# A change to a kernel

A Trainium2 kernel in raw Bass. Each change is traced through the code before it is run; then its result is given, and at the end why.

## The inputs

From the reference program:

~~~python
D_MODEL = 1024
BATCH = 1
SEQ = 512
DEPTH = 1
CTX_LEN = 256
GRID_W = 64
D_MIX = D_MODEL
D_CONV = D_MIX // 2
D_RWKV = D_MIX - D_CONV
RWKV_HEAD = 64
RWKV_HEADS = D_RWKV // RWKV_HEAD
W_LORA = 64
A_LORA = 64
G_LORA = 128
N_DIR = 2
D_FF = ((8 * D_MODEL // 3 + 127) // 128) * 128
PROJ = 3 * D_CONV + 3 * D_RWKV + W_LORA + A_LORA + G_LORA
RMS_EPS = 1e-6
GN_EPS = 64e-5
DECAY_SCALE = math.exp(-0.5)
MIX_WIDTH = D_MODEL
HG_HEADS = 4
HG_DK = 128
HG_DV = 128
HG_KEY_WIDTH = HG_HEADS * HG_DK
HG_VAL_WIDTH = HG_HEADS * HG_DV
HG_CHUNK = 64
ATT_HEADS = 8
ATT_KV_HEADS = 2
ATT_GROUP = ATT_HEADS // ATT_KV_HEADS
ATT_HD = 64
ATT_Q_WIDTH = ATT_HEADS * ATT_HD
ATT_KV_WIDTH = ATT_KV_HEADS * ATT_HD
WINDOW = 128
ATT_BLOCK = 128
HG_COLS = 2 * HG_KEY_WIDTH + 2 * HG_VAL_WIDTH
ATT_COLS = ATT_Q_WIDTH + 2 * ATT_KV_WIDTH
IN_COLS = HG_COLS + ATT_COLS
D_FF_2 = 2816
CONV_W = 3
EPS = 1e-6
_drawn_inputs = setup_inputs
def setup_inputs(seed=0):
    out = dict(first_inputs(seed))
    for name, value in second_inputs(seed + 1).items():
        if name != "x":
            out[name + "_2"] = value
    return out
def setup_inputs(seed=0):
    import zlib
    import numpy as np
    out = dict(_drawn_inputs(seed))
    spreads = {}
    factors = {'ctx': 3.706,
     'c_ctx': 8.0,
     'rw_w_up': 3.573,
     'rw_k_k': 8.0,
     'rw_k_a': 5.677,
     'rw_ln_g': 3.886,
     'rw_ln_b': 8.0,
     'ffn_conv_b': 8.0,
     'b_attn_2': 3.978,
     'hg_norm_w_2': 5.973,
     'sinks_2': 8.0,
     'norm_ffn_w_2': 3.902,
     'conv_b_2': 5.795,
     'final_norm_w_2': 2.865}
    for name, (base, spread) in spreads.items():
        noise = np.random.default_rng([zlib.crc32(name.encode()), seed]).standard_normal(out[name].shape)
        drawn = base * np.exp(spread * noise) if base else spread * noise
        out[name] = __import__('jax').numpy.asarray(drawn.astype(out[name].dtype))
    for name, factor in factors.items():
        out[name] = (out[name] * factor).astype(out[name].dtype)
    return out
~~~

## The kernel

This version passes the check below. Parts that the changes do not touch are left out, as marked.

~~~python
from contextlib import ExitStack
import numpy as np
import concourse.bass as bass
from concourse import mybir
F32 = mybir.dt.float32
F32R = mybir.dt.float32r
U32 = mybir.dt.uint32
ALU = mybir.AluOpType
ACT = mybir.ActivationFunctionType
AX = mybir.AxisListType
P = 128
D = 1024
KB = D // P
TX = 512
TC = 256
# ... lines 16 to 25 left out
L = 64
NJ = 4
NCC, NCX = TC // L, TX // L
NC = NCC + NCX
# ... lines 30 to 48 left out
for _name, _w in (("ident", P), ("ones", P), ("headones", P), ("sel", 4), ("sums", 2), ("maskw", 2 * (LEVELS - 1) * 32),
# ... lines 50 to 56 left out
def constants():
# ... lines 58 to 61 left out
    def both(a):
        return np.concatenate([a, a])
    put("ident", np.eye(P))
# ... lines 65 to 80 left out
        before, upto = (t < s, t <= s) if d == 0 else (t > s, t >= s)
        masknr.append(np.concatenate([np.where(before, -1.0, 0.0), upto], 1))
        maskkr.append(np.concatenate([before, upto], 1))
    for name, a in (("maskw", maskw), ("masky1", masky1), ("masknr", masknr), ("maskkr", maskkr)):
        put(name, both(np.stack(a, 1)))
# ... lines 86 to 131 left out
def two_blocks(nc, xT, ctxT, vec, con, band, w8, w11, lora, gup, outT):
    with ExitStack() as ctx:
# ... lines 134 to 136 left out
        def sem(*names):
            for name in names:
                s[name] = ctx.enter_context(nc.semaphore(name))
        banks = [ctx.enter_context(nc.psum_tensor(f"bank{b}", [P, 512], F32)) for b in range(8)]
# ... lines 141 to 144 left out
        mod = sb("mod", [P, 6 * KB, 2])
# ... lines 146 to 167 left out
        w_down = [overlay(f"w_down{c}", a, F32R, 2, HALF, P) for c, a in enumerate((at_ffn + n_ffn, at_w))]
# ... lines 169 to 171 left out
        def pieces(name, *at):
            return [overlay(f"{name}{c}", a, F32R, 2, KB, P) for c, a in enumerate(at)]
# ... lines 174 to 181 left out
        w_out = pieces("w_out", 0, at_kk)
# ... lines 183 to 189 left out
        w_of = {"W_IN": w_in, "W_INB": w_in, "W_INC": w_in, "W_OUT": w_out, "UP1": w_up, "W_IN2": w_in2,
                "W_OUT2": w_out2, "UP2": w_up}
        arena = sb("arena", [P, NARENA])
        class Area:
            def __init__(self, at=0, of=None):
                self.at, self.of = at, arena if of is None else of
            def take(self, *shape):
# ... lines 197 to 201 left out
                return a.rearrange(f"p ({names}) -> p {names}",
                                   **{f"d{i}": n for i, n in enumerate(shape)}) if len(shape) > 1 else a
        def vcol(name, *shape):
# ... lines 205 to 209 left out
            return a.rearrange(f"p ({names}) -> p {names}", **{f"d{i}": n for i, n in enumerate(shape)})
        def kcol(name, *shape):
# ... lines 212 to 216 left out
            return a.rearrange(f"p ({names}) -> p {names}", **{f"d{i}": n for i, n in enumerate(shape)})
        def spread(a, *shape):
            return a.unsqueeze(len(a.shape)).broadcast_to([P, *shape])
        ident, ones, headones = kcol("ident"), kcol("ones"), kcol("headones")
# ... lines 221 to 237 left out
        kT, vT, lowT = kv[:, 0:4], kv[:, 4:8], kv[:, 8]
# ... lines 239 to 244 left out
        ada_row = Area(2 * KB * P).take(4, 4 * P)
        gates = Area(staged).take(2, 2, NC, NJ, L)
        at_scan = staged + 4 * NC * NJ * L
# ... lines 248 to 253 left out
        v_tok = xa.take(NC, NJ, L)
# ... lines 255 to 257 left out
        class Scan:
            def __init__(self):
                self.S = AS.take(2, NJ, HD)
# ... lines 261 to 263 left out
            def rest(self, d):
                A = AS if d else AV
                self.ktrt = A.take(3, NJ, 2 * L)
                self.nr, self.kr = (A.take(2, NJ, 2 * L) for _ in range(2))
                self.cum = A.take(NJ, L)
                self.bh, self.kh, self.X, self.Y, self.gu = (AS.take(NJ, L) for _ in range(5))
                self.w = AS.take(NJ, 32)
                self.tok = AS.take(2, NJ, L)
                self.plast = AS.take(3, NJ)
        scans = [Scan(), Scan()]
        assert AS.at <= at_up
        for d, sc in enumerate(scans):
# ... lines 276 to 289 left out
        qh, kh, vv, g2, aq = (A5.take(4, TX) for _ in range(5))
# ... lines 291 to 315 left out
        def keys_of(i):
            return slice(0 if i else HC, 2 * HC)
        sem("x_in", "ctx_in", "vec_in", "con_in", "con_in2", "lora_in", "ada_in0", "ada_in1", "ada_in2", "slot_in0", "slot_in1")
        sem("product", "taken")
        sem("silu_c", "ada_row", "ada_turned", "mod", "squares", "square_sum", "mean_sq", "root", "root_mm", "sq_acc", "normed")
        sem("w_hi", "w_lo", "h_f", "h_hi", "act_hi", "act_lo")
        sem("silu_pad", "head_sq", "head_sum", "head_rec", "head_root", "low_tanh", "conv_ready", "presets", "rkr",
            "z_mm", "gate", "pre_mm", "pre_out")
        sem("y_mean", "y_centred", "y_root_mm", "g_sig", "gate_mm", "mixed")
        per_scan = ("cum", "pe", "einv", "kt", "rt", "bh", "kd", "kh", "nr_mm", "nr", "kr_mm", "kr", "tok_mm", "tok",
# ... lines 326 to 331 stand in the diff
            "h_o_mm", "h_o", "h_r_mm", "h_n")
        sem("a_s_mm", "a_ds", "a_p", "a_es", "a_pn", "a_v_mm", "a_v", "a_t_mm", "a_t", "a_o_mm", "a_o")
        sem("mix2", "out")
        sem("dve_step", "act_step", "pool_step")
        class Steps:
            def __init__(self, eng, name):
                self.eng, self.sem, self.n, self.per, self.i = eng, s[name], 0, 0, 0
            def do(self, ins):
                ins.then_inc(self.sem, 1)
                self.n += 1
            def last(self, but=0):
                self.eng.wait_ge(self.sem, self.n - but + self.per * self.i)
# ... lines 344 to 353 left out
        def place(d, n):
            if n < NCC:
                return n * L if d == 0 else TC - L - n * L
            return TC + (n - NCC) * L if d == 0 else TT - L - (n - NCC) * L
        def side(a, l, e):
            return a.rearrange("p (b e s) -> p b e s", e=2, s=1 << l - 1)[:, :, e, :]
# ... lines 360 to 365 stand in the diff
        st = rstd_c[:, 0:8]
        sums_a = [banks[4 + b][:, 0:1] for b in range(4)]
        sums_b = [banks[2][:, 0:1], banks[3][:, 0:1], banks[0][:, 0:1], banks[2][:, 1:2]]
        rr = rstd[:, :]
        FIRST = SLOT["W_IN"]
        TAKEN_IN = 35
        block = ctx.enter_context(nc.Block())
        @block.sync
        def _(sp):
            def load(g, i, src, at, used):
                if used is not None:
                    sp.wait_ge(s[used[0]], used[1])
                if src is w8:
# ... lines 379 to 384 left out
            def load_stage(name, src, at, begun=0):
                g = SLOT[name]
                _, n, per = next(st for st in STAGES if st[0] == name)
                for u in range(begun, min(2, n)):
                    load(g + u, 0, src, at + u, FREED[g + u - 2] if g > FIRST else None)
                if n > 3:
                    with sp.Fori(1, n // 2) as i:
                        for u in range(2):
                            by, n0 = FREED[g + u]
                            step = FREED[g + u + 2][1] - n0
                            load(g + u, i, src, at + u, (by, n0 - step + step * i))
                if n > 2 and n % 2:
                    load(g, n // 2, src, at, FREED[g + n - 3])
# ... lines 398 to 421 left out
            for n, slot in enumerate((2, 3, 0, 1, 4, 5, 10, 8, 9, 6, 7)):
# ... lines 423 to 435 left out
        def _(pe):
# ... lines 437 to 443 left out
            def ada_sums(g):
                pe.wait_ge(s["ada_row"], g + 1)
                for m in range(2 * g, 2 * g + 2):
                    last = mm(banks[3][:, 2 * m:2 * m + 2], ada_row[:, m // 4, P * (m % 4):P * (m % 4) + P], quarters,
# ... lines 448 to 456 left out
            def blocks_summed(sums, src, first, last):
                for b, to in enumerate(sums):
                    ins = mm(to, src[:, P * b:P * b + P], ones[:, 0:1], start=first, stop=last)
# ... lines 460 to 466 left out
            def root_spread(bank, at):
                for b in range(4):
                    last = mm(bank[:, P * b:P * b + P], st[:, at + b:at + b + 1].broadcast_to([P, P]), ident, start=True,
# ... lines 470 to 473 left out
            def split_product(out, w, n, hi, lo, k0, first, last, when=None):
                for k in range(n):
                    if when is not None:
                        pe.wait_ge(s[when[0]], when[1] + k + 1)
                    for m, (a, b) in enumerate(((0, lo), (1, hi), (0, hi))):
# ... lines 479 to 481 left out
            def paired_product(outs, ws, hi, lo, normed):
                for k in range(KB):
                    pe.wait_ge(s["normed"], normed + k + 1)
                    for out, w in zip(outs, ws):
                        for m, (a, b) in enumerate(((0, lo), (1, hi), (0, hi))):
# ... lines 487 to 490 left out
            def stage(name, prods, taken, normed=None, before_last=None, base=0, begun=False):
# ... lines 492 to 494 left out
                def body(i, u):
# ... lines 496 to 498 left out
                    if start and u == 0 and normed is not None:
# ... lines 500 to 502 left out
                        paired_product([banks[c][:, 0:t] for c, (_, _, t) in enumerate(prods)], w_of[name],
                                       *prods[0][1], normed)
                        return
                    for c, (blk, (hi, lo), t) in enumerate(prods):
# ... lines 507 to 571 left out
                ada_rows(ada_w[g], banks[4 + g % 4][:, 0:2 * P])
                if g > 0:
                    ada_sums(g - 1)
            ada_sums(7).then_inc(s["ada_turned"], 1)
            stage("W_IN", [(0, hx, TX), (1, hx, TX)], 0, normed=0)
            pe.wait_ge(s["taken"], 16)
            pe.wait_ge(s["normed"], 2 * KB)
# ... lines 579 to 584 stand in the diff
            def tiles(out, lhs, rhs):
# ... lines 586 to 591 stand in the diff
                    pe.wait_ge(s["pre_out"], j)
                for b in range(TT // P):
                    out = banks[7][:, P * b:P * b + P] if b < 2 else banks[6][:, P * (b - 2):P * (b - 2) + P]
                    for e, r in enumerate(HALVES):
                        last = mm(out[r], stat[:, b, 2 * j + e:2 * j + e + 1].broadcast_to([P, HD]), ident, start=True,
                                  stop=True)
                last.then_inc(s["pre_mm"], 1)
            def gate_terms(i):
                d, j = i // NJ, i % NJ
                w, a, c = banks[3 * (i % 2):3 * (i % 2) + 3]
                if i >= 2:
                    pe.wait_ge(s["gate"], i - 1)
                for k, (out, r) in enumerate(((w, HALVES[0]), (a, HALVES[1]))):
                    mm(out[:, :], up[r, d, k, j, :], lowT[r, TC:TT], start=True, stop=True)
                for k in range(2):
                    last = mm(c[:, TC * k:TC * k + TC], up[:, d, k, j, :], lowT[:, 0:TC], start=True, stop=True)
                last.then_inc(s["z_mm"], 1)
# ... lines 609 to 616 stand in the diff
                mm(banks[6 + j % 2][:, :], headones, rkr[:, j, :], start=True, stop=True).then_inc(s["pre_mm"], 1)
            pe.wait_ge(s["taken"], TAKEN_IN)
            pe.wait_ge(s["head_root"], 1)
            pe.wait_ge(s["lora_in"], 32)
            kk_spread(0)
            pe.wait_ge(s["low_tanh"], 1)
            gate_terms(0)
# ... lines 624 to 640 left out
            pe.wait_ge(s["pre_out"], 2 * NJ + NC // 2)
            pe.wait_ge(s["presets"], 8)
            def scores_b(q, d):
                sc, isx = scans[d], q >= NCC
                done("kt", d, q + 1)
                done("bh", d, q + 1)
                if isx:
                    done("rt", d, q - NCC + 1)
                done("nr", d, q)
                done("y_out", d, q - 2 - NCC + 1)
                if q > 0:
                    pe.wait_ge(s[("ada_row", "mod")[d]], (8, 1)[d] + min(q, 8))
                n = 2 * L if isx else L
                tiles(lambda j, r: bank[d][0][r, 2 * L * j:2 * L * j + n], lambda j, r: sc.bh[r, j, :],
                      lambda j, r: sc.ktrt[r, q % 3, j, 0:n]).then_inc(s[f"nr_mm{d}"], 1)
            def scores_k(q, d):
                sc = scans[d]
# ... lines 658 to 717 stand in the diff
                if l == 2:
                    done("nr", d, m + 1)
                    done("Y", d, 5 * m)
                tiles(lambda j, r: bank[d][2][r, 32 * j:32 * j + 32], lambda j, r: sc.nr[r, m % 2, j, 0:L],
                      lambda j, r: side(sc.X[r, j, :], l, d)).then_inc(s[f"nx_mm{d}"], 1)
            def dx(m, d, l):
                sc = scans[d]
# ... lines 725 to 730 left out
                if l < LEVELS:
                    last = tiles(lambda j, r: bank[d][2][r, 128 + 32 * j:160 + 32 * j], lambda j, r: turn[r, j, :],
                                 lambda j, r: sc.w[r, j, :])
                else:
                    last = tiles(lambda j, r: bank[d][2][r, 128 + 32 * j:160 + 32 * j], lambda j, r: sc.w6[r, j, :],
                                 lambda j, r: side(sc.Y[r, j, :], l, 1 - d))
                last.then_inc(s[f"dx_mm{d}"], 1)
            def ada_parts(n):
                done("nr", 0, n + 2)
# ... lines 740 to 748 left out
                                      tile_position=(0, 32 * q))
                    last.then_inc(s["product"], 1)
            def ada_select(n):
                pe.wait_ge(s["ada_row"], 8 + n + 2)
                done("nr", 1, n + 2)
                for u in range(2):
                    for c in range(2):
# ... lines 756 to 785 stand in the diff
                if ada:
                    ada_select(n)
                if inv:
# ... lines 789 to 801 stand in the diff
                    for d in both:
                        scores_b(q, d)
                if inv:
                    for d in both:
                        dx(m, d, 5)
                if prep:
                    scores_k(q, 0)
                if inv:
                    for d in both:
# ... lines 811 to 813 left out
                if inv:
                    for d in both:
                        dx(m, d, 6)
            for d in both:
# ... lines 818 to 831 left out
            for j in range(NJ):
                for b in range(4):
                    for e, r in enumerate(HALVES):
                        last = mm(banks[j][r, P * b:P * b + P], yst[:, b, j, e:e + 1].broadcast_to([P, HD]), ident,
# ... lines 836 to 852 left out
            last_block = slice(TX - P, TX)
# ... lines 854 to 869 left out
            def same_token():
                pe.wait_ge(s["taken"], 51 + 8)
                pe.wait_ge(s["keys_hg"], NH)
                k, q = flat2(kh), flat2(qh)
                for b in range(NHB):
                    for p in range(0, P, LOW):
                        at = slice(HC * b + p, HC * b + p + LOW)
# ... lines 877 to 879 left out
            def level_low(l):
# ... lines 881 to 884 left out
                for b in range(NHB):
                    for p in range(0, P, LOW):
                        at = slice(HC * b + p, HC * b + p + LOW)
# ... lines 888 to 907 left out
            def values_of(hd):
                pe.wait_ge(s["taken"], 51 + 8 + hd + 1)
                for n in range(NB):
                    last = nc.tensor.transpose(banks[4 + hd][:, HC * n:HC * n + HC], vv[:, hd, HC * n:HC * n + HC], ident)
                last.then_inc(s["h_v_mm"], 1)
            def attended_values():
                pe.wait_ge(s["taken"], 51 + 14)
                pe.wait_ge(s["h_v"], 1)
                for n in range(NB):
                    last = nc.tensor.transpose(banks[4][:, HC * n:HC * n + HC], av[:, HC * n:HC * n + HC], ident)
                last.then_inc(s["a_v_mm"], 1)
            def keys_turned(hd):
# ... lines 920 to 924 left out
                for n in range(NB):
                    last = nc.tensor.transpose(banks[2 + hd % 2][:, HC * n:HC * n + HC],
                                               Z[0][:, TX * hd + HC * n:TX * hd + HC * n + HC], ident)
                last.then_inc(s["h_k_mm"], 1)
            def state_terms2():
                pe.wait_ge(s["h_k"], NH)
                pe.wait_ge(s["h_v"], NH)
                for n in range(NB - 1):
                    for hd in range(NH):
                        at = slice(HC * n, HC * n + HC)
# ... lines 935 to 937 left out
            def outputs(hd):
# ... lines 939 to 943 left out
                for n in range(NB):
                    at = slice(HC * n, HC * n + HC)
# ... lines 946 to 957 left out
            def roots_spread(hd):
# ... lines 959 to 963 left out
                for n in range(NB):
                    q = NB * hd + n
                    last = mm(banks[hd % 2][:, HC * n:HC * n + HC], st2[:, q:q + 1].broadcast_to([P, P]), ident,
                              start=True, stop=True)
                last.then_inc(s["h_r_mm"], 1)
            def scores2(u):
# ... lines 970 to 980 left out
                for a in range(2):
                    for g, r in enumerate(HALVES):
# ... lines 983 to 986 left out
            def weights_turned(u):
# ... lines 988 to 993 left out
                for g in range(2):
                    for a in range(2):
                        for c in range(0 if u % NB else 1, 2):
                            last = nc.tensor.transpose(banks[2 + g][:, 2 * HC * a + HC * c:2 * HC * a + HC * c + HC],
                                                       pp[u % 4][:, g, a, HC * c:HC * c + HC], ident)
                last.then_inc(s["a_t_mm"], 1)
            def attended(u):
# ... lines 1001 to 1007 left out
                for a in range(2):
                    for c in range(first, 2):
                        for g, r in enumerate(HALVES):
# ... lines 1011 to 1013 left out
            def out2_begun(first, last):
                for n in range(first, last):
                    k = MIXED[n]
                    pe.wait_ge(s["normed"], 6 * KB + n + 1)
                    for c in range(2):
                        for m, (a, b) in enumerate(((0, mx_lo), (1, mx_hi), (0, mx_hi))):
# ... lines 1020 to 1103 left out
        def _(se):
# ... lines 1105 to 1109 left out
            def squares(src, to, after=None):
                for k in range(KB):
                    if after:
                        se.wait_ge(s[after[0]], after[1] + k + 1)
                    act_f(to[:, k, :], src[:, k, :], ACT.Square).then_inc(s["squares"], 1)
# ... lines 1115 to 1169 left out
            for g in range(8):
# ... lines 1171 to 1175 left out
                act_f(ada_row[:, g // 2, at:at + 2 * P], banks[4 + g % 4][:, 0:2 * P],
                      ACT.Copy).then_inc(s["ada_row"], 1)
# ... lines 1178 to 1237 left out
            def done(name, d, count):
                if count > 0:
                    se.wait_ge(s[f"{name}{d}"], count)
            def update_in(n, d, k):
                done("gu_mm", d, 2 * n + k + 1)
                act_f(scans[d].gu, four(bank[d][3], NJ * L * k, L), ACT.Copy,
                      scale=1.0 if k else -1.0).then_inc(s[f"gu{d}"], 1)
# ... lines 1245 to 1256 left out
            def tok_out(m, d):
                done("tok_mm", d, m + 1)
                done("ds_mm", d, m)
                act_f(scans[d].tok.rearrange("p k j f -> p (k j f)"), bank[d][1][:, :], ACT.Copy).then_inc(s[f"tok{d}"], 1)
# ... lines 1261 to 1264 left out
            def scores_out(q, d):
                done("nr_mm", d, q + 1)
                act_f(scans[d].nr[:, q % 2, :, 0:L], four(bank[d][0], 0, L, 2 * L), ACT.Copy,
                      scale=-1.0).then_inc(s[f"nr{d}"], 1)
            se.wait_ge(s["presets"], 8)
            for n in range(-2, NC):
# ... lines 1271 to 1277 left out
                if -1 <= n < 7:
                    se.wait_ge(s["product"], DONE[SLOT["ADA2"] + 2 * (n + 1) + 1])
                    act_f(ada_row2.rearrange("p u t -> p (u t)"), banks[0][:, 0:2 * P], ACT.Copy).then_inc(s["ada_row"], 1)
# ... lines 1281 to 1289 left out
            for d in range(2):
                se.wait_ge(s[f"y_mm{d}"], NCX)
# ... lines 1292 to 1414 left out
            def weights_out(u):
# ... lines 1416 to 1419 left out
                for g in range(2):
                    src = banks[2 + g][:, :].rearrange("p (a c t) -> p a c t", a=2, c=2)
# ... lines 1422 to 1431 left out
            def mixed_high(k, src, ready, count):
                se.wait_ge(s[ready], count)
                act_f(mx_hi[:, k, :], src, ACT.Copy).then_inc(s["h_hi"], 1)
# ... lines 1435 to 1535 left out
        def _(pool):
# ... lines 1537 to 1540 left out
            for d, sc in enumerate(scans):
                nc.gpsimd.memset(sc.S, 0.0).then_inc(s["presets"], 1)
# ... lines 1543 to 1547 left out
            def done(name, d, count):
                if count > 0:
                    pool.wait_ge(s[f"{name}{d}"], count)
# ... lines 1551 to 1615 left out
        def _(dve):
# ... lines 1617 to 1625 left out
            def token_means(to, sums, inc=None):
                norms[0] += 1
                dve.wait_ge(s["square_sum"], norms[0])
                for b, a in enumerate(sums):
# ... lines 1630 to 1634 left out
            def token_roots_twice():
# ... lines 1636 to 1640 left out
                for b, a in enumerate(sums_b):
# ... lines 1642 to 1648 left out
            def norm(to, src, r, gain):
                for k in range(KB):
                    V.scalar_tensor_tensor(to[:, k, :], src[:, k, :], gain[:, k:k + 1], r, ALU.mult,
# ... lines 1652 to 1658 left out
            def norm_split(gain, shift=None, to=hf, src=x, r=rstd[:, :], parts=(hf_hi, hf_lo)):
                for k in range(KB + 1):
                    if k < KB:
                        V.scalar_tensor_tensor(to[:, k, :], src[:, k, :], gain[:, k:k + 1], r, ALU.mult,
# ... lines 1663 to 1694 left out
            V.tensor_tensor(mod[:, 0:16, :], banks[3][:, 0:32].rearrange("p (m c) -> p m c", c=2),
                            spread(vcol("adab")[:, 0:16], 16, 2), ALU.add).then_inc(s["mod"], 1)
            dve.wait_ge(s["mod"], 1)
            for c in range(2):
                steps.do(V.scalar_tensor_tensor(gains[:, c, :], mod[:, 8:16, c], 1.0, vcol("n1"), ALU.add,
# ... lines 1700 to 1703 left out
            norm_split(gains[:, 0], mod[:, 0:8, 0], h, x, rstd[:, :], hx)
# ... lines 1705 to 1717 left out
            norm_split(gains[:, 1], mod[:, 0:8, 1], hc, ctx_sb, rstd_c[:, :], hc_)
# ... lines 1719 to 1760 left out
            for i in range(NC // 2):
                dve.wait_ge(s["pre_mm"], NJ + i + 1)
                V.tensor_copy(v_tok[:, 2 * i:2 * i + 2].rearrange("p c j f -> p (c j f)"),
                              banks[6 + i % 2][:, :]).then_inc(s["pre_out"], 1)
            for j in range(NJ):
                dve.wait_ge(s["pre_mm"], NJ + NC // 2 + j + 1)
                V.tensor_tensor(bonus[:, j, :], banks[6 + j % 2][:, :], vT[:, j, TC:TT],
                                ALU.mult).then_inc(s["pre_out"], 1)
            def done(name, d, count):
                if count > 0:
                    dve.wait_ge(s[f"{name}{d}"], count)
# ... lines 1772 to 1775 left out
            def running_sums(q, d):
                done("bh", d, q)
                done("kh", d, q)
                to, gate = flat(scans[d].cum), flat(gates[:, d, 0, place(d, q) // L])
# ... lines 1780 to 1782 left out
            def keys(q):
                for d, sc in enumerate(scans):
                    done("tok_mm", d, q)
                    steps.do(V.scalar_tensor_tensor(sc.kh, gates[:, d, 1, place(d, q) // L], -1.0,
                                                    spread(vcol("ka"), NJ, L), ALU.add, ALU.mult))
                steps.last()
                for d, sc in enumerate(scans):
                    at = place(d, q)
                    V.scalar_tensor_tensor(sc.kh, sc.kh, 1.0, kT[:, :, at:at + L], ALU.add,
                                           ALU.mult).then_inc(s[f"kd{d}"], 1)
            def w_out(m, d, l):
                sc = scans[d]
                done("nx_mm", d, 5 * m + l - 1)
                to = sc.w if l < LEVELS else sc.w6[:, :, 32 * d:32 * d + 32]
                V.tensor_tensor(to, four(bank[d][2], 0, 32), over(maskw[:, d, l - 2]), ALU.mult).then_inc(s[f"w{d}"], 1)
            def x_out(m, d, l):
                sc = scans[d]
                done("dx_mm", d, 5 * m + l - 1)
                add = bank[d][2][:, 128:256].rearrange("p (b t) -> p b t", t=1 << l - 1)
                early = sides(sc.X, l, d)
                V.tensor_tensor(early, add, early, ALU.add).then_inc(s[f"X{d}"], 1)
            def x_turned(m, d, l):
                sc = scans[d]
                done("X", d, 5 * m + l)
                if l == 2:
                    done("gu_mm", d, 2 * m)
                V.transpose(flat(sc.Y), flat(sc.X)).then_inc(s[f"Y{d}"], 1)
            def y_last(m, d):
                sc = scans[d]
# ... lines 1812 to 1815 left out
            def first_level(q, d):
                sc = scans[d]
                done("nr", d, q + 1)
                done("dx_mm", d, 5 * (q - 1) + 1)
                late = sc.Y1.rearrange("p j (b e) -> p j b e", e=2)[:, :, :, 1 - d]
                data = sc.nr[:, q % 2, :, 0:L].rearrange("p j (b e) -> p j b e", e=2)[:, :, :, 1 - d]
                V.copy_predicated(late, over(masky1[:, d]).bitcast(U32), data).then_inc(s[f"Y1{d}"], 1)
            def first_turned(q, d):
                sc = scans[d]
# ... lines 1825 to 1827 left out
            def scores_out(q, d, k):
                sc = scans[d]
                name = ("nr", "kr")[k]
                mask = (masknr, maskkr)[k][:, d]
                n = 2 * L if q >= NCC else L
                done(f"{name}_mm", d, q + 1)
                V.tensor_tensor((sc.nr, sc.kr)[k][:, q % 2, :, 0:n], four(bank[d][k], 0, n, 2 * L), over(mask[:, 0:n]),
                                ALU.mult).then_inc(s[f"{name}{d}"], 1)
            def state_out(n):
                for d, sc in enumerate(scans):
                    done("ds_mm", d, n + 1)
                    done("einv", d, n + 1)
                    steps.do(V.tensor_tensor(sc.S[:, (n + 1) % 2], four(bank[d][3], 0, L), sc.S[:, n % 2], ALU.add))
                    steps.last()
                    V.tensor_tensor(sc.S[:, (n + 1) % 2], sc.S[:, (n + 1) % 2], spread(sc.plast[:, n % 3, :], NJ, HD),
                                    ALU.mult).then_inc(s[f"S{d}"], 1)
            def second_result(n, d):
                done("y_mm", d, n - NCC + 1)
                done("y_out", 1 - d, NC - n)
                at = place(d, n) - TC
                y = y_sum[:, :, at:at + L]
                V.tensor_tensor(y, four(bank[d][0], 0, L), y, ALU.add).then_inc(s[f"y_out{d}"], 1)
            both = (0, 1)
            dve.wait_ge(s["gate"], 2 * NJ)
            dve.wait_ge(s["presets"], 8)
            for n in range(-2, NC):
                m, q = n + 1, n + 2
                inv, prep, ada = 0 <= m < NC, q < NC, -1 <= n < 7
                if inv:
                    for d in both:
                        w_out(m, d, 2)
                if prep:
                    for d in both:
                        running_sums(q, d)
                if inv:
                    for d in both:
                        x_out(m, d, 2)
                        x_turned(m, d, 2)
                if 0 <= n < NC - 1:
                    state_out(n)
                if inv:
                    for d in both:
                        w_out(m, d, 3)
                if prep:
                    keys(q)
                if ada:
                    at = 16 + 4 * (n + 1)
                    dve.wait_ge(s["ada_turned"], n + 3)
                    V.tensor_tensor(mod[:, at:at + 4, :], banks[4][:, 0:8].rearrange("p (m c) -> p m c", c=2),
                                    spread(vcol("adab")[:, at:at + 4], 4, 2), ALU.add).then_inc(s["mod"], 1)
                if inv:
                    for d in both:
                        x_out(m, d, 3)
                        x_turned(m, d, 3)
                if n >= NCC + NCX // 2:
                    for d in both:
                        second_result(n, d)
                if inv:
                    for d in both:
                        w_out(m, d, 4)
                    for d in both:
                        x_out(m, d, 4)
                        x_turned(m, d, 4)
                    for d in both:
                        w_out(m, d, 5)
                if prep and q >= NCC:
                    for d in both:
                        scores_out(q, d, 0)
                if inv:
                    for d in both:
                        x_out(m, d, 5)
                    for d in both:
                        x_turned(m, d, 5)
                if prep:
                    for d in both:
                        first_level(q, d)
                if inv:
                    for d in both:
                        w_out(m, d, 6)
                if prep:
                    for d in both:
                        first_turned(q, d)
                    scores_out(q, 0, 1)
                if inv:
                    for d in both:
# ... lines 1913 to 1940 left out
            def residual_tile(p0, p, m, bank, gate):
# ... lines 1942 to 1945 left out
                else:
                    V.scalar_tensor_tensor(xm, bank[:, :], mod[:, bass.ds(gate + m, 1), 0], xm, ALU.mult,
# ... lines 1948 to 1969 left out
            steps.do(V.scalar_tensor_tensor(gain2[:, :], mod[:, 4 * KB:5 * KB, 0], 1.0, vcol("n2"), ALU.add,
# ... lines 1971 to 1976 left out
            norm_split(gain2, mod[:, 3 * KB:4 * KB, 0], r=banks[4][:, :])
# ... lines 1978 to 2059 left out
            def forget(hd):
# ... lines 2061 to 2064 left out
                V.tensor_scalar(kh[:, hd, :], cum[:, hd, :], -1.0, 1.0, ALU.mult, ALU.add).then_inc(s["keys_hg"], 1)
# ... lines 2066 to 2084 left out
            def scale(l):
# ... lines 2086 to 2089 left out
                V.tensor_tensor(z[0], z[0], halves(flat2(kh), l)[0], ALU.mult).then_inc(s["h_z"], 1)
# ... lines 2091 to 2198 left out
            V.tensor_tensor(Z[0], Z[0], flat2(kh), ALU.mult).then_inc(s["h_z"], 1)
# ... lines 2200 to 2274 left out
    w8 = np.concatenate([ada[:16], _tiles(w_in), ada[16:], _tiles(g["w_out"][0]), _tiles(up1),
                         _tiles(w_in2), _tiles(w_out2), _tiles(up2)])
# ... lines 2277 to 2328 left out
~~~

## The check

Each version is built for the chip and then run in the instruction-level simulator with its race detector on. The run must end, and the outputs must be finite and agree with the reference within bounds. A version can fail by a data race, a semaphore race, a deadlock, NaN or inf, wrong values, a read of memory that it has not written, or a refusal by the build. The simulator fills memory that was never written with NaN and refuses most reads of bytes that still belong to an earlier tile. The race detector takes semaphore waits and drains, with what follows from them, as order. Queue order serves between TensorE's matmuls and transposes, except in the row-tile case below; on another engine it does not order a compute instruction's write after an earlier compute instruction's read, whatever the distance. It also counts as data races, when nothing orders them, two engines on one PSUM bank and 32-partition quadrant, reads included; two matmuls from different row tiles of one tiling mode into one bank and quadrant; and two Pool instructions in which different Q7 cores both read or both write the same 16 partitions, the cores being counted from each operand's start partition. A wait on an engine's compute instruction covers its earlier compute instructions. Most reads of SBUF or PSUM bytes last written under another tensor's name are refused, padding included.

## Change 1, to the kernel above

~~~diff
--- before.py
+++ after.py
@@ -326,6 +326,7 @@
                     "gu_mm", "gu", "ds_mm", "S", "y_mm", "y_out", "nx_mm", "w", "dx_mm", "X", "Y1", "Y")
         for d in range(2):
             sem(*(f"{n}{d}" for n in per_scan))
+        sem("state_half", "terms_half", "turned_half", "results_half")
         sem("pads_clean", "gate_in", "first_tap", "conv", "silu", "val_free")
         sem("masks_in", "lb", "forget", "cum_f", "cum_scan", "keys_hg", "g_silu", "pads2")
         sem("h_d", "h_e", "h_z", "h_mm", "h_s", "h_t", "h_ec", "h_qe", "h_v_mm", "h_v", "h_k_mm", "h_k", "h_ds", "h_S",
@@ -360,6 +361,7 @@
         def sides(a, l, e):
             return a.rearrange("p j (b e s) -> p (j b) e s", e=2, s=1 << l - 1)[:, :, e, :]
         HALVES = (slice(0, HD), slice(HD, P))
+        CROSSED = ((HALVES[0], HALVES[1]), (HALVES[1], HALVES[0]))
         bank = [banks[0:4], banks[4:8]]
         def four(b, at, w, of=None):
             return b[:, at:at + NJ * (of or w)].rearrange("p (j t) -> p j t", j=NJ)[:, :, 0:w]
@@ -579,6 +581,7 @@
             stage("W_INB", [(0, hx, TX), (1, hx, TX), (1, hc_, TC)], 16)
             pe.wait_ge(s["taken"], 19)
             stage("W_INC", [(0, hx, TX), (0, hc_, TC), (1, hx, TX), (1, hc_, TC)], 19, before_last=head_sums)
+            both = (0, 1)
             def done(name, d, count):
                 if count > 0:
                     pe.wait_ge(s[f"{name}{d}"], count)
@@ -586,6 +589,11 @@
                 for j in range(NJ):
                     for r in HALVES:
                         last = mm(out(j, r), lhs(j, r), rhs(j, r), start=True, stop=True)
+                return last
+            def crossed_tiles(out, lhs, rhs):
+                for j in range(NJ):
+                    for r, o in CROSSED:
+                        last = mm(out(j, o), lhs(j, r), rhs(j, r), start=True, stop=True)
                 return last
             def kk_spread(j):
                 if j:
@@ -609,8 +617,9 @@
             def values_turned(i):
                 pe.wait_ge(s["pre_out"], NJ + max(i - 1, 0))
                 for c in range(2):
-                    last = tiles(lambda j, r: banks[6 + i % 2][r, 4 * L * c + L * j:4 * L * c + L * j + L],
-                                 lambda j, r: vT[r, j, L * (2 * i + c):L * (2 * i + c) + L], lambda j, r: ident[r, r])
+                    last = crossed_tiles(lambda j, r: banks[6 + i % 2][r, 4 * L * c + L * j:4 * L * c + L * j + L],
+                                         lambda j, r: vT[r, j, L * (2 * i + c):L * (2 * i + c) + L],
+                                         lambda j, r: ident[r, r])
                 last.then_inc(s["pre_mm"], 1)
             def bonus_sum(j):
                 pe.wait_ge(s["pre_out"], NJ + NC // 2 + j - 1)
@@ -658,60 +667,102 @@
                 done("kh", d, q + 1)
                 done("tok", d, q)
                 n = 2 * L if q >= NCC else L
-                tiles(lambda j, r: bank[d][1][r, 2 * L * j:2 * L * j + n], lambda j, r: sc.kh[r, j, :],
-                      lambda j, r: sc.ktrt[r, q % 3, j, 0:n]).then_inc(s[f"kr_mm{d}"], 1)
-            def turned(m, d):
-                sc = scans[d]
-                done("kr", d, m + 1)
-                for k, src in enumerate((sc.bh, sc.kh)):
-                    last = tiles(lambda j, r: bank[d][1][r, NJ * L * k + L * j:NJ * L * k + L * j + L],
-                                 lambda j, r: src[r, j, :], lambda j, r: ident[r, r])
-                last.then_inc(s[f"tok_mm{d}"], 1)
-            def state_in(n, d):
-                sc = scans[d]
-                done("kr", d, n + 1)
-                done("S", d, n)
-                v_in = v_tok[:, place(d, n) // L]
+                crossed_tiles(lambda j, r: bank[d][1][r, 2 * L * j:2 * L * j + n], lambda j, r: sc.kh[r, j, :],
+                              lambda j, r: sc.ktrt[r, q % 3, j, 0:n]).then_inc(s[f"kr_mm{d}"], 1)
+            def turned(m, part):
+                if part == 0:
+                    for d in both:
+                        done("kr", d, m + 1)
+                else:
+                    pe.wait_ge(s["turned_half"], 2 * m + 2)
+                straight, across = part, 1 - part
                 for j in range(NJ):
-                    out = bank[d][3][:, L * j:L * j + L]
+                    at = L * j
                     for r in HALVES:
-                        mm(out[r], sc.ktrt[r, n % 3, j, 0:L], sc.S[r, n % 2, j, :], start=True, stop=False)
+                        a = mm(bank[straight][1][r, at:at + L], scans[straight].bh[r, j, :], ident[r, r], start=True,
+                               stop=True)
+                    at = NJ * L + L * j
+                    for r, o in CROSSED:
+                        b = mm(bank[across][1][o, at:at + L], scans[across].kh[r, j, :], ident[r, r], start=True,
+                               stop=True)
+                a.then_inc(s[f"tok_mm{straight}" if part else "turned_half"], 1)
+                b.then_inc(s[f"tok_mm{across}" if part else "turned_half"], 1)
+            def state_in(n, part):
+                if part == 0:
+                    for d in both:
+                        done("kr", d, n + 1)
+                        done("S", d, n)
+                else:
+                    pe.wait_ge(s["state_half"], 2 * n + 2)
+                straight, across = part, 1 - part
+                sc, other = scans[straight], scans[across]
+                v_in = v_tok[:, place(across, n) // L]
+                for j in range(NJ):
+                    at = slice(L * j, L * j + L)
                     for r in HALVES:
-                        last = mm(out[r], sc.kr[r, n % 2, j, 0:L], v_in[r, j, :], start=False, stop=True)
-                last.then_inc(s[f"gu_mm{d}"], 1)
+                        a = mm(bank[straight][3][r, at], sc.ktrt[r, n % 3, j, 0:L], sc.S[r, n % 2, j, :],
+                               start=part == 0 and j == 0, stop=part == 1 and j == NJ - 1)
+                    for r, o in CROSSED:
+                        b = mm(bank[across][3][o, at], other.kr[r, n % 2, j, 0:L], v_in[r, j, :],
+                               start=part == 0 and j == 0, stop=part == 1 and j == NJ - 1)
+                a.then_inc(s[f"gu_mm{straight}" if part else "state_half"], 1)
+                b.then_inc(s[f"gu_mm{across}" if part else "state_half"], 1)
             def updates(n, d):
                 sc = scans[d]
                 done("gu", d, 2 * n + 1)
                 done("Y", d, 5 * n + 5)
                 tiles(lambda j, r: bank[d][3][r, NJ * L + L * j:NJ * L + L * j + L], lambda j, r: sc.Y[r, j, :],
                       lambda j, r: sc.gu[r, j, :]).then_inc(s[f"gu_mm{d}"], 1)
-            def state_terms(n, d):
-                sc = scans[d]
-                done("gu", d, 2 * n + 2)
-                done("tok", d, n + 1)
-                v_in = v_tok[:, place(d, n) // L]
+            def state_terms(n, part):
+                if part == 0:
+                    for d in both:
+                        done("gu", d, 2 * n + 2)
+                        done("tok", d, n + 1)
+                else:
+                    pe.wait_ge(s["terms_half"], 2 * n + 2)
+                straight, across = part, 1 - part
+                sc, other = scans[straight], scans[across]
+                v_in = v_tok[:, place(across, n) // L]
                 for j in range(NJ):
-                    out = bank[d][3][:, L * j:L * j + L]
+                    at = slice(L * j, L * j + L)
                     for r in HALVES:
-                        mm(out[r], sc.tok[r, 0, j, :], sc.gu[r, j, :], start=True, stop=False)
+                        a = mm(bank[straight][3][r, at], sc.tok[r, 0, j, :], sc.gu[r, j, :],
+                               start=part == 0 and j == 0, stop=part == 1 and j == NJ - 1)
+                    for r, o in CROSSED:
+                        b = mm(bank[across][3][o, at], other.tok[r, 1, j, :], v_in[r, j, :],
+                               start=part == 0 and j == 0, stop=part == 1 and j == NJ - 1)
+                a.then_inc(s[f"ds_mm{straight}" if part else "terms_half"], 1)
+                b.then_inc(s[f"ds_mm{across}" if part else "terms_half"], 1)
+            def results(n, part):
+                at_half = 4 * (n - NCC) + 2 * part
+                if part == 0:
+                    for d in both:
+                        done("gu", d, 2 * n + 2)
+                        done("nr", d, min(n + 2, NC))
+                        pe.wait_ge(s[("ada_row", "mod")[d]], (8, 1)[d] + min(n + 2, 8))
+                else:
+                    pe.wait_ge(s["results_half"], at_half)
+                if part == 2:
+                    for d, sc in enumerate(scans):
+                        for j in range(NJ):
+                            for r in HALVES:
+                                last = mm(bank[d][0][r, L * j:L * j + L], sc.gu[r, j, :],
+                                          sc.nr[r, n % 2, j, L:2 * L], start=False, stop=j == NJ - 1)
+                        last.then_inc(s[f"y_mm{d}"], 1)
+                    return
+                straight, across = part, 1 - part
+                sc, other = scans[straight], scans[across]
+                v_in = v_tok[:, place(across, n) // L]
+                for j in range(NJ):
+                    at = slice(L * j, L * j + L)
                     for r in HALVES:
-                        last = mm(out[r], sc.tok[r, 1, j, :], v_in[r, j, :], start=False, stop=True)
-                last.then_inc(s[f"ds_mm{d}"], 1)
-            def results(n, d):
-                sc = scans[d]
-                done("gu", d, 2 * n + 2)
-                done("nr", d, min(n + 2, NC))
-                pe.wait_ge(s[("ada_row", "mod")[d]], (8, 1)[d] + min(n + 2, 8))
-                v_in = v_tok[:, place(d, n) // L]
-                for j in range(NJ):
-                    out = bank[d][0][:, L * j:L * j + L]
-                    for r in HALVES:
-                        mm(out[r], sc.S[r, n % 2, j, :], sc.ktrt[r, n % 3, j, L:2 * L], start=True, stop=False)
-                    for r in HALVES:
-                        mm(out[r], v_in[r, j, :], sc.kr[r, n % 2, j, L:2 * L], start=False, stop=False)
-                    for r in HALVES:
-                        last = mm(out[r], sc.gu[r, j, :], sc.nr[r, n % 2, j, L:2 * L], start=False, stop=True)
-                last.then_inc(s[f"y_mm{d}"], 1)
+                        a = mm(bank[straight][0][r, at], sc.S[r, n % 2, j, :], sc.ktrt[r, n % 3, j, L:2 * L],
+                               start=part == 0 and j == 0, stop=False)
+                    for r, o in CROSSED:
+                        b = mm(bank[across][0][o, at], v_in[r, j, :], other.kr[r, n % 2, j, L:2 * L],
+                               start=part == 0 and j == 0, stop=False)
+                a.then_inc(s["results_half"], 1)
+                b.then_inc(s["results_half"], 1)
             def nx(m, d, l):
                 sc = scans[d]
                 done("X", d, 5 * m + l - 1)
@@ -756,30 +807,32 @@
                         last = mm(banks[4][:, 4 * u + 2 * c:4 * u + 2 * c + 2], ada_row2[:, u, :], select[:, c, :],
                                   start=True, stop=True)
                 last.then_inc(s["ada_turned"], 1)
-            both = (0, 1)
             for n in range(-2, NC):
                 m, q = n + 1, n + 2
                 inv, prep, ada = 0 <= m < NC, q < NC, -1 <= n < 7
                 if n >= 0:
-                    for d in both:
-                        state_in(n, d)
+                    state_in(n, 0)
                 if inv:
                     for d in both:
                         nx(m, d, 2)
                 if n >= 0:
-                    for d in both:
-                        updates(n, d)
+                    state_in(n, 1)
                 if inv:
                     for d in both:
                         dx(m, d, 2)
                 if ada:
                     ada_parts(n)
+                if n >= 0:
+                    for d in both:
+                        updates(n, d)
+                if 0 <= m < NC - 1:
+                    turned(m, 0)
                 if 0 <= n < NC - 1:
-                    for d in both:
-                        state_terms(n, d)
+                    state_terms(n, 0)
                 if 0 <= m < NC - 1:
-                    for d in both:
-                        turned(m, d)
+                    turned(m, 1)
+                if 0 <= n < NC - 1:
+                    state_terms(n, 1)
                 if inv:
                     for d in both:
                         nx(m, d, 3)
@@ -789,13 +842,18 @@
                     for d in both:
                         dx(m, d, 3)
                 if n >= NCC:
-                    for d in both:
-                        results(n, d)
+                    results(n, 0)
                 if inv:
                     for d in both:
                         nx(m, d, 4)
+                if n >= NCC:
+                    results(n, 1)
+                if inv:
                     for d in both:
                         dx(m, d, 4)
+                if n >= NCC:
+                    results(n, 2)
+                if inv:
                     for d in both:
                         nx(m, d, 5)
                 if prep:
~~~

### Trace

1. The diff, hunk by hunk.
- Four new semaphores: `state_half`, `terms_half`, `turned_half`, `results_half`.
- `CROSSED`: pairs row half r with the other output half o.
- `both` is defined earlier on the TensorE side; `crossed_tiles` is new.
- `values_turned` fills banks 6 and 7 with halves exchanged, hence `v_tok`.
- `scores_k` fills `bank[d][1]` crossed, hence `kr`.
- `turned` splits into two parts over `bank[0][1]` and `bank[1][1]`.
- `state_in` and `state_terms` split into two parts over `bank[d][3]`; `results` into three over `bank[d][0]`. `start` is now only on j == 0 of part 0.
- The loop interleaves the parts with `nx` and `dx`; `updates` moves after `ada_parts`, and `results(n, 2)` after `dx(m, d, 4)`.

2. Do the halves still match? `v_tok` half o holds the head of half r, and so does `kr`, through `crossed_tiles`. `state_in` contracts `other.kr[r]` with `v_in[r]`, both holding the exchanged head, into o, the head's own half. `tok[:, 1]` comes from crossed `kh` and meets `v_in[r]` into o; `tok[:, 0]` from straight `bh` meets `gu[r]` into r. In `results`, `v_in[r]` meets `other.kr[r]` into o. The masks pass through `both(a)`, identical on the two halves, so masking the exchanged `kr` changes nothing. Values match.

3. Does any row tile meet another in one bank and quadrant? Take part 0 of `state_in`: banks[3] gets rows 0-63 into partitions 0-63 and rows 64-127 into 64-127; banks[7] gets rows 0-63 into 64-127 and rows 64-127 into 0-63. Each bank and quadrant has one row tile. Part 1 exchanges the banks, and `pe.wait_ge(s["state_half"], 2 * n + 2)` precedes it. Part 0 gives 2 increments per trip: n = 0 waits for 2, n = 5 for 12, n = 11 for 24. `b` is issued last, and the full count needs it. `terms_half` (n = 0..10) and `turned_half` (m = 0..10) count the same way. `results_half` gives 4 per n: at n = 4 waits are 2 then 4, at n = 8, 18 then 20, at n = 11, 30 then 32. Part 2 writes straight after the crossed tile in bank 0, covered by the second wait.

4. Does one `start` per half serve four j slices? The Trainium skill's PSUM page says that a first matmul clears the written bits of the whole bank on the quadrants written, and a later one overwrites where the bit is clear. For `state_in`, j = 0 clears for its half, j = 1..3 overwrite, part 1 adds. A `start=True` write into that bank between the parts would break the sum: `nx` writes `bank[d][2]`, `turned` writes `bank[d][1]`, and `updates`, which writes the upper half of `bank[d][3]`, follows `gu` of `state_in`. Between parts of `results` only `nx` and `dx` run, in bank 2. Sums hold.

5. Do banks 0 and 4, shared with the modulation, stay guarded? Part 0 of `results` keeps the waits on `ada_row` and `mod` for both d. At n = 6, these ask ada_row >= 16 and mod >= 9. It also keeps `nr`. `scores_b` still waits `y_out` before overwriting. Closed.

6. Does the `bank[d][1]` chain hold? `scores_k` waits `tok` up to q, so the earlier token tiles were read. `turned(m, 0)` waits `kr` m + 1 for both d. `tok_mm0` rises on the part 1 `b`, `tok_mm1` on the part 1 `a`; part 0 is already complete by `turned_half`. `tok_out` waits `ds_mm` m, that is `state_terms(m - 1)`, before overwriting `tok`. Ordered.

7. Does the new queue order still interlock with VectorE? The early part: `x_turned(m, d, 2)` waits `gu_mm` 2m, given by `updates(n)`, issued after `dx(m, d, 2)`; that `dx` needs only `w_out(m, d, 2)`, ahead of `x_turned` on VectorE. `state_out(n)` waits `ds_mm`, issued before `nx(m, d, 3)`, while `w_out(m, d, 3)` follows `state_out`. `keys` waits `tok_mm`, given before `nx(m, d, 3)`. No cycle here.

8. The late part. VectorE issues, in order, `x_out(m, d, 3)`, `x_turned(m, d, 3)`, then `if n >= NCC + NCX // 2: ... second_result(n, d)`, then `w_out(m, d, 4)`. NCC = 256/64 = 4, NCX = 512/64 = 8, so `second_result` runs from n = 8. It begins with `done("y_mm", d, n - NCC + 1)`: y_mm >= 5 at n = 8. TensorE's order is now `results(n, 0)`, `nx(m, d, 4)`, `results(n, 1)`, `dx(m, d, 4)`, `results(n, 2)`. Only `results(n, 2)` contains `last.then_inc(s[f"y_mm{d}"], 1)`. Can TensorE pass `dx(m, d, 4)` first?

9. At n = 8, m = 9 < 12, so `inv` is true. `dx(9, d, 4)` takes `sc.w[r, j, :]` as its moving operand, which `w_out(9, d, 4)` writes. The opening lines of `dx`, where its wait would be, are left out; its operand is VectorE's `sc.w` at that level, rewritten for each level, so the right value requires waiting for that increment (w >= 5·9 + 3 = 48). VectorE is in front of it, held in `second_result(8, 0)` on `y_mm0 >= 5`, which stands at 4 after n = 4..7. TensorE holds at `dx`, so `results(8, 2)` is never issued. The two engines wait on each other. If `dx` did not wait, it would read stale `w`; nothing printed suggests that.

10. Do earlier trips escape? For n = 4..7, `second_result` is not called, so VectorE reaches `w_out(m, d, 4)` and `dx` proceeds. The old order gave `y_mm` before `nx(m, d, 4)`, so the wait at n = 8 could be met there. VectorE's order is untouched by the diff.

11. Weighing: layout, flags, row tiles and half counts close. The certain fault is the circular wait at n = 8: `second_result(8, 0)` needs `y_mm0` of `results(8, 2)`, behind `dx(9, d, 4)`, which needs `w_out(9, d, 4)`, behind `second_result`. It does not depend on timing. The forecast is a deadlock.

Verdict before the run: it deadlocks (chance of passing: 3 in 100).

### Result

The version deadlocked.

~~~text
DeadlockException: Deadlock detected!
simulate(): machine quiescent with 9 timeline(s) still parked — deadlock:
  Core 0: DVE waits for PE, PE waits for DVE.
  The program has branches, so an instruction said to be still to come may never run.
  Core 0: DVE is stuck at I-12799 (EventSemaphore, just before kernel.py:1907): y_mm0 (Sem167) is 4 and must be >= 5. PE I-5528 (Matmult, kernel.py:749) would add 1, but comes 25 instructions after I-5501, where PE is stuck; 3 more instructions would add to it.
  Core 0: PE is stuck at I-5501 (EventSemaphore, just before kernel.py:591): w0 (Sem170) is 47 and must be >= 48. DVE I-12805 (TensorTensor, kernel.py:1855) would add 1, but comes 4 instructions after I-12799, where DVE is stuck; 12 more instructions would add to it.
  Core 0: SP is stuck at I-155 (DMACopy, kernel.py:386): w_lo (Sem125) is 26 and must be >= 28. DVE I-13090 (TensorTensor, kernel.py:1739) would add 1, but comes 164 instructions after I-12799, where DVE is stuck; 77 more instructions would add to it.
  Core 0: PL is stuck at I-11449 (EventSemaphore, just before kernel.py:1611): pe0 (Sem150) is 22 and must be >= 23. ACT I-10216 (Activation, kernel.py:1310) would add 1, but comes 6 instructions after I-10205, where ACT is stuck; 1 more instruction would add to it.
  Core 0: ACT is stuck at I-10205 (Activation, kernel.py:13
~~~

## Trying a fix

Steps 8 and 9 found this: `DVE` wants `y_mm0` 5 and has 4, the add lying 25 `PE` instructions beyond `dx`, where `PE` wants `w0` 48 and has 47. The repair issues `results(n, 2)` before `dx(m, d, 4)`; VectorE's order and the split stay.

~~~diff
--- before.py
+++ after.py
@@ -849,9 +849,8 @@
                 if n >= NCC:
                     results(n, 1)
+                    results(n, 2)
                 if inv:
                     for d in both:
                         dx(m, d, 4)
-                if n >= NCC:
-                    results(n, 2)
                 if inv:
                     for d in both:
~~~

`nx(m, d, 4)` needs only `X` of level 3, which VectorE gives before `second_result`, so `y_mm` 5 can arrive and `w_out` 4 follow. Half counts stay: part 2 still waits for 4 increments per trip, and only bank 2 is written between the parts. The remaining risk is a fault hidden in trips 8 to 11 or after the loop, such as a left-out wait guarding `ktrt`; it looks small. Chance of passing: 88 in 100.

The patched version passed the check.

The pass confirms that no second fault lay behind the deadlock in the check; it was not run on a chip. The patch cures the fault: `y_mm` no longer lies behind an operand that VectorE holds back. It gives up one interleaving, `dx(m, d, 4)` between parts 1 and 2 of `results`; `nx(m, d, 4)` still separates parts 0 and 1. That level 3 brings `X` to the awaited count rests partly on left-out lines, and the run bears it out.

## Why change 1 failed

The rule that decides comes from the code's order: an increment that another engine waits for must not be queued behind work that needs something queued after that wait. Before the change all of `results` was issued ahead of `nx(m, d, 4)`, and this protected the same VectorE order. A chip would hang too: the Trainium skill's page on hangs names unsatisfiable semaphore waits as a cause.

The trace in hindsight. The forecast was right, and for the right cause. Steps 8 and 9 decided it.

Step 9 rested on the unprinted opening of `dx`; the message settles that doubt, since TensorE is parked on the very wait that the step inferred.

Step 7 says that `dx` at level 2 "needs only `w_out(m, d, 2)`". The printed matmul also reads `turn`, whose definition and waits are left out, so "only" was a guess; the run passed that place in every trip up to n = 8.

The counts in steps 3 to 6 recount correctly. The patched version's pass supports the crossed layout and the accumulation flags in the simulator.

To carry over. When a change moves the increment of a semaphore later in one engine's queue, as the split of `results` did here, find each other engine's wait on that semaphore and check that everything now issued ahead of the increment can be met without instructions queued behind that wait, including in trips where the wait first appears.
